# A change to a kernel

A Trainium2 kernel in raw Bass. Each change is traced through the code before it is run; then its result is given, and at the end why.

## The inputs

From the reference program:

~~~python
D_MODEL = 1024
BATCH = 1
SEQ = 256
DEPTH = 2
GRID_W = 64
CTX_LEN = 256
RWKV_HEADS = 8
RWKV_HEAD_DIM = 64
RWKV_WIDTH = RWKV_HEADS * RWKV_HEAD_DIM
DECAY_LORA = 64
AAA_LORA = 64
GATE_LORA = 128
N_DIR = 2
GN_EPS = 64e-5
MLA_HEADS = 8
QK_NOPE = 64
QK_ROPE = 32
QK_HEAD = QK_NOPE + QK_ROPE
V_HEAD = 64
MLA_WIDTH = MLA_HEADS * V_HEAD
Q_LORA = 384
KV_LORA = 128
ROPE_AXIS = QK_ROPE // 2
ROPE_THETA = 10000.0
Q_BLOCK = 128
FNO_GROUPS = 8
FNO_GROUP_DIM = 64
FNO_WIDTH = FNO_GROUPS * FNO_GROUP_DIM
N_BRANCH = 3
N_RWKV_IN = 3 * RWKV_WIDTH + N_DIR * DECAY_LORA + N_DIR * AAA_LORA + GATE_LORA
N_MLA_IN = Q_LORA + KV_LORA + QK_ROPE
N_IN = N_RWKV_IN + N_MLA_IN + FNO_WIDTH + N_BRANCH * D_MODEL
IN_SPLITS = (N_RWKV_IN, N_RWKV_IN + N_MLA_IN, N_RWKV_IN + N_MLA_IN + FNO_WIDTH)
FFN_HIDDEN = ((8 * D_MODEL + 3 * 256 - 1) // (3 * 256)) * 256
RMS_EPS = 1e-6
kernel_name = "hybrid_rwkv7_mla_fnet_dit_block"
~~~

The reference program's inputs, by name, type and shape:

~~~text
x: float32 [1, 256, 1024]
c: float32 [1, 1024]
ctx: float32 [1, 256, 1024]
c_ctx: float32 [1024]
w_mod: float32 [2, 1024, 6144]
b_mod: float32 [2, 6144]
g_norm1: float32 [2, 1024]
w_in: float32 [2, 1024, 6048]
mu_prev: float32 [2, 1920]
mu_next: float32 [2, 1920]
w0: float32 [2, 2, 512]
w2: float32 [2, 2, 64, 512]
a0: float32 [2, 2, 512]
a2: float32 [2, 2, 64, 512]
k_k: float32 [2, 512]
k_a: float32 [2, 512]
r_k: float32 [2, 8, 64]
g2: float32 [2, 128, 512]
gn_w: float32 [2, 512]
gn_b: float32 [2, 512]
w_rwkv_o: float32 [2, 512, 1024]
g_cq: float32 [2, 384]
g_ckv: float32 [2, 128]
w_uq: float32 [2, 384, 768]
w_ukv: float32 [2, 128, 1024]
g_qn: float32 [2, 96]
g_kn: float32 [2, 96]
w_mla_o: float32 [2, 512, 1024]
w_fno: float32 [2, 512, 1024]
w_out: float32 [2, 1024, 1024]
g_norm2: float32 [2, 1024]
w_ffn_in: float32 [2, 1024, 5632]
w_ffn_out: float32 [2, 2816, 1024]
~~~

## The kernel

This version passes the check below. Parts that the changes do not touch are left out, as marked.

~~~python
from contextlib import ExitStack
import concourse.bass as bass
import numpy as np
from concourse import mybir
FP32 = mybir.dt.float32
FP32R = mybir.dt.float32r
ACT = mybir.ActivationFunctionType
ALU = mybir.AluOpType
AX = mybir.AxisListType
P = 128
D = 1024
DT = D // P
SEQ = 256
CTX = 256
TOK = CTX + SEQ
DEPTH = 2
GRID_W = 64
HEADS = 8
HD = 64
PAIRS = HEADS // 2
WIDTH = HEADS * HD
# ... lines 22 to 25 left out
QK_NOPE, QK_ROPE = 64, 32
QK = QK_NOPE + QK_ROPE
VH = 64
# ... lines 29 to 37 left out
RMS_EPS = 1e-6
# ... lines 39 to 43 left out
SLOTS = 3
SLOT = 2048
CHUNKS = 3
CHUNK_W = SLOT // 2
# ... lines 48 to 56 left out
def shape_constants():
# ... lines 58 to 63 left out
    pick = np.zeros((PAIRS, 2, HD, HEADS))
    for g in range(HEADS):
        pick[g // 2, g % 2, :, g] = 1.0
    pick = pick.reshape(PAIRS, P, HEADS)
# ... lines 68 to 76 left out
    cos, sin = np.ones((QK, SEQ)), np.zeros((QK, SEQ))
# ... lines 78 to 93 left out
        earlier = (lambda a, b: a < b) if d == 0 else (lambda a, b: a > b)
# ... lines 95 to 112 left out
        self.base = 0
        self.made = 0
        Signal.every.append(self)
    def mark(self, ins):
        self.made += Signal.trips
        return ins.then_inc(self.sem, 1)
# ... lines 119 to 134 left out
def build_in(ctx, nc, ins, out):
    def sb(name, shape):
        return ctx.enter_context(nc.sbuf_tensor(name, shape, FP32))
    def sig(name):
        return Signal(ctx, nc, name)
    X = sb("X", [P, DT, TOK])
    ident = sb("ident", [P, P])
    ones = sb("ones", [P, P])
# ... lines 143 to 147 left out
    pick = sb("pick", [QK, 4 * HEADS])
# ... lines 149 to 159 left out
    g_head = sb("g_head", [QK, 2])
# ... lines 161 to 165 left out
    BANK = ctx.enter_context(nc.psum_tensor("BANK", [P, 8, 512], FP32))
    arena = (nc.sbuf_base + 63) // 64 * 64
    arena_n = (nc.sbuf_usable_end - arena) // 64 * 16
    def place(name, at, n, dtype=FP32):
        return nc.alloc_sbuf_tensor_at(name, [P, n], dtype, offset=arena + 4 * at)[:]
    def parts(name, at, tiles, n=TOK):
        return [place(f"{name}_{x}", at + i * tiles * n, tiles * n, FP32R).rearrange("p (k t) -> p k t", t=n)
                for i, x in enumerate(("high", "low"))]
    WORK0 = SLOTS * SLOT
    RING = place("RING", 0, SLOTS * SLOT).rearrange("p (s n) -> p s n", s=SLOTS)
    H0 = arena_n - 2 * DT * TOK
    W0 = H0 - 2 * CHUNKS * CHUNK_W
    WORK_N = arena_n - WORK0
    WORK = place("WORK", WORK0, WORK_N)
    HS = parts("H", H0, DT)
    WS2 = parts("W", W0, CHUNKS, CHUNK_W)
    def carve(mem, at, *shape):
        n = 1
        for s in shape:
            n *= s
        flat = mem[:, at:at + n]
        if len(shape) == 1:
            return flat
        names = "abcd"[:len(shape)]
        return flat.rearrange(f"p ({' '.join(names)}) -> p {' '.join(names)}",
                              **{k: s for k, s in zip(names[1:], shape[1:])})
    def v(name, i):
        at = VEC_AT[name][0] + i
        return vec[:, at:at + 1]
    slot_full = [ctx.enter_context(nc.semaphore(f"slot_full_{s}")) for s in range(SLOTS)]
    slot_used = sig("slot_used")
    ring = {"next": 0}
    class Loads:
# ... lines 199 to 224 left out
        def arrived(self, pe, i):
            n = self.first + i
            pe.wait_ge(slot_full[n % SLOTS], 16 * (n // SLOTS + 1))
            return self.view(i)
    class Chunks:
# ... lines 230 to 260 left out
        def arrived(self, pe, c):
            if c >= self.early:
                pe.wait_ge(*low_ready(c + 1 - self.early))
            return self.part(0, c), self.part(1, c)
        def high_ahead(self, act, before=None):
# ... lines 266 to 270 left out
        def low_ahead(self, dve, before=None):
# ... lines 272 to 286 left out
    pe_sig, act_sig, dve_sig, pool_sig = sig("pe_step"), sig("act_step"), sig("dve_step"), sig("pool_step")
    rows_turned = sig("rows_turned")
    turned_out = sig("turned_out")
    squares = sig("squares")
    sums = sig("sums")
    inverse_rms = sig("inverse_rms")
    scaled = sig("scaled")
    h_ready = sig("h_ready")
    product = sig("product")
    evacuated = sig("evacuated")
    first_cut = sig("first_cut")
    gate_ready = sig("gate_ready")
    merged = sig("merged")
# ... lines 300 to 335 left out
        def _(pool):
            nc.gpsimd.memset(ones[:], 1.0)
            pool_sig.mark(nc.gpsimd.memset(pick[:], 0.0))
            pool.wait_ge(*pool_sig(1))
            nc.gpsimd.memset(pick[:, 2 * HEADS - 1:2 * HEADS], 1.0)
        @block.tensor
        def _(pe):
            pe.wait_ge(consts_in, 16 * 11)
            for k in range(DT):
                for t in range(4):
                    last = nc.tensor.transpose(BANK[:, k, t * P:(t + 1) * P], tokens_in[:, t, k * P:(k + 1) * P], ident[:])
                rows_turned.mark(last)
            pe.wait_ge(*turned_out(1))
            rows_turned.mark(nc.tensor.transpose(BANK[:, 0, 0:2 * DT], c_rows, ident[0:2 * DT, 0:2 * DT]))
        @block.vector
        def _(dve):
            for k in range(DT):
                dve.wait_ge(*rows_turned(k + 1))
                turned_out.mark(nc.vector.tensor_copy(X[:, k], BANK[:, k]))
            dve.wait_ge(*act_sig(2))
            nc.vector.tensor_tensor(SILU_C[1], silu_c[:], SILU_C[0].bitcast(FP32), ALU.subtract)
        @block.scalar
        def _(act):
            act.wait_ge(*rows_turned(DT + 1))
            act_sig.mark(nc.scalar.activation(silu_c[:].rearrange("p k s -> p s k"),
                                              BANK[:, 0, 0:2 * DT].rearrange("p (s k) -> p s k", s=2), ACT.Silu))
            act.wait_ge(*act_sig(1))
            act_sig.mark(nc.scalar.activation(SILU_C[0], silu_c[:], ACT.Copy))
# ... lines 364 to 370 left out
            def _(sp):
                w.issue(sp, ahead)
# ... lines 373 to 410 left out
            def _(act):
                for c in range(CHUNKS):
                    w.high(act, c)
                for g in range(GROUPS):
                    for c in range(4):
                        w.high(act, 4 * g + c + CHUNKS)
                    act.wait_ge(*slot_used(4 * g + 4))
                    if g >= 4:
                        act.wait_ge(*turned_out(g - 3))
                    evacuated.mark(nc.scalar.activation(mod_rows[0:2, g % 4], BANK[0:2, 4 + g % 4], ACT.Copy))
# ... lines 421 to 446 left out
    def norm(scale, shift, t0, ahead, save=False):
        n = TOK - t0
        sq = carve(WORK, 0, DT, TOK)
# ... lines 450 to 454 left out
            def _(act):
                for k in range(DT):
                    squares.mark(nc.scalar.activation(sq[:, k, t0:], X[:, k, t0:], ACT.Square))
                ahead.high_ahead(act)
                act.wait_ge(*dve_sig(2))
                inverse_rms.mark(nc.scalar.activation(rms[:, t0:], rms[:, t0:], ACT.Sqrt))
                for i, (k, s) in enumerate(cells):
                    a, b = s * CTX, (s + 1) * CTX
                    act.wait_ge(*scaled(i + 1))
                    gate_ready.mark(nc.scalar.activation(HS[0][:, k, a:b], sq[:, k, a:b], ACT.Identity, bias=shift[:, k, s:s + 1]))
# ... lines 465 to 502 left out
            def _(pool):
                for i, (k, s) in enumerate(cells):
                    if i % 3 == 2:
                        a, b = s * CTX, (s + 1) * CTX
                        pool.wait_ge(*gate_ready(i + 1))
                        pool_sig.mark(nc.gpsimd.tensor_scalar(sq[:, k, a:b], sq[:, k, a:b], shift[:, k, s:s + 1], None, ALU.add))
                        pool.wait_ge(*pool_sig(i // 3 + 1))
                        evacuated.mark(nc.gpsimd.tensor_tensor(HS[1][:, k, a:b], sq[:, k, a:b], HS[0][:, k, a:b].bitcast(FP32), ALU.subtract))
            @block.sync
            def _(sp):
                if save:
                    sp.wait_ge(*h_ready(len(cells) - len(cells) // 3))
                    sp.wait_ge(*evacuated(len(cells) // 3))
                    for x in range(2):
                        sp.dma_start(H_DRAM[x], HS[x].bitcast(FP32).rearrange("p k t -> p (k t)")).then_inc(h_saved, 16)
# ... lines 518 to 526 left out
            def _(sp):
                w.issue(sp)
                sp.wait_ge(h_saved, 32 * (l + 1))
            @block.tensor
            def _(pe):
                product.count(pe)
                for m in range(1, Z_TILES):
                    wm = w.arrived(pe, m)
                    if m >= 4:
                        pe.wait_ge(*evacuated(m - 3))
                    for k in range(DT):
                        last = product3(BANK[:, m % 4], [x[:, k] for x in wm], [x[:, k] for x in HS], k == 0, k == DT - 1)
                    product.mark(last)
            @block.scalar
            def _(act):
                for c in range(CHUNKS):
                    w.high(act, c)
                for m in range(Z_TILES):
                    act.wait_ge(*product(m + 1))
                    first_cut.mark(nc.scalar.activation(Z[:, m], BANK[:, m % 4], ACT.Copy, scale=mu_self[:, m:m + 1]))
                    w.high(act, m + CHUNKS)
# ... lines 548 to 571 left out
    def features():
# ... lines 573 to 577 left out
        with stage() as block:
            @block.gpsimd
            def _(pool):
                for x in range(2):
                    high_ready.mark(nc.gpsimd.memset(gate_w[:, x], 0.0))
                pool_sig.mark(nc.gpsimd.memset(chunk_start, 1.0))
                pool.wait_ge(*pool_sig(1))
                pool_sig.mark(nc.gpsimd.memset(chunk_start.rearrange("p (c t) -> p c t", t=CHUNK)[:, :, 0:1], 0.0))
                for j in range(PAIRS):
                    for d in range(NDIR):
                        pool.wait_ge(*h_ready(NDIR * j + d + 1))
                        nc.gpsimd.tensor_tensor(KD[d][:, j], KD[d][:, j], Z[:, Z_K + j], ALU.mult)
# ... lines 590 to 606 left out
            def _(pe):
# ... lines 608 to 612 left out
                for x, z in enumerate((Z_W, Z_A)):
# ... lines 614 to 622 left out
                    if x == 0:
                        pe.wait_ge(*inverse_rms(1))
# ... lines 625 to 627 left out
            def _(dve):
# ... lines 629 to 635 left out
                dve.wait_ge(*first_cut(1))
# ... lines 637 to 639 left out
                dve.wait_ge(*pool_sig(2))
                c = 1
                for d in range(NDIR):
                    for j in range(PAIRS):
                        dve.wait_ge(*gate_ready(NDIR * j + d + 1))
# ... lines 645 to 648 left out
                for j in range(PAIRS):
                    dve.wait_ge(*merged(j + 1))
# ... lines 651 to 653 left out
                for j in range(PAIRS):
                    for d in range(NDIR):
                        dve.wait_ge(*gate_ready(NDIR * PAIRS + NDIR * j + d + 1))
                        h_ready.mark(nc.vector.tensor_scalar(KD[d][:, j], BB[d][:, j], v("k_a", j), ka_rest[:, j:j + 1], ALU.mult, ALU.add))
                        dve.wait_ge(*h_ready(NDIR * j + d + 1))
# ... lines 659 to 666 left out
        for i, (mem, at, end) in enumerate(free):
# ... lines 668 to 725 left out
        def _(sp):
            for s in scan_signals:
                sp.sem_inc(s.sem, 1)
                s.made += 1
    Signal.end_stage()
    NL = LEVELS - 1
# ... lines 732 to 737 left out
    def scan(context_y):
# ... lines 739 to 751 left out
        def at_step(s, i, k=1, n=0):
            return s.sem, s.base + k * i + n
# ... lines 754 to 761 left out
        with stage() as block:
# ... lines 763 to 793 left out
            def _(act):
# ... lines 795 to 811 left out
                def step(i, need_y, more):
# ... lines 813 to 826 left out
                    for l in range(1, LEVELS):
                        for d in range(NDIR):
                            act.wait_ge(*at_step(s_x1[d], i, NL, l))
                            cols = slice(0, HD) if l < NL else first_half(d)
# ... lines 831 to 854 left out
            def _(dve):
# ... lines 856 to 878 left out
                def step(i, need_y, more):
# ... lines 880 to 902 left out
                    for l in range(1, LEVELS):
                        for d in range(NDIR):
# ... lines 905 to 909 left out
                            else:
                                for h in range(2):
                                    rows, cols = of_head(h, first_half(d)), later_half(d)
# ... lines 913 to 945 left out
            def _(pe):
# ... lines 947 to 961 left out
                def step(i, need_y, more):
                    for d in range(NDIR):
                        bank = 4 * d
# ... lines 965 to 1047 left out
    TILES = PAIRS * TOK
    OR0 = WORK0 + F0 + 3 * TILES + TOK * 2
    O_R = parts("o_rwkv", OR0, PAIRS)
    def rwkv_output(l, t0, ahead):
# ... lines 1052 to 1057 left out
        with stage() as block:
            @block.sync
            def _(sp):
                ahead.start(sp, SLOTS)
                for x in range(2):
                    sp.dma_start(HS[x].bitcast(FP32).rearrange("p k t -> p (k t)"), H_DRAM[x]).then_inc(h_back, 16)
                sp.wait_ge(h_back, 32 * (l + 1))
            @block.tensor
            def _(pe):
                for j in range(PAIRS):
                    sums.mark(nc.tensor.matmul(BANK[:, j, 0:n], head_ones[:], Y[:, j, t0:], start=True, stop=True))
                for j in range(PAIRS):
                    pe.wait_ge(*scaled(j + 1))
                    product.mark(nc.tensor.matmul(BANK[:, 4 + j, 0:n], head_ones[:], A1[:, j, t0:], start=True, stop=True))
                for j in range(PAIRS):
                    pe.wait_ge(*squares(j + 1))
# ... lines 1074 to 1077 left out
                for j in range(PAIRS):
                    pe.wait_ge(*evacuated(j + 1))
                    product.mark(nc.tensor.matmul(BANK[:, 4 + j, 0:n], g2_sb[:, j * P:(j + 1) * P], Z[:, Z_G, t0:], start=True, stop=True))
                pe.wait_ge(*inverse_rms(1))
# ... lines 1082 to 1084 left out
            def _(act):
                for j in range(PAIRS):
                    act.wait_ge(*dve_sig(3 * j + 3))
                    squares.mark(nc.scalar.activation(A2[:, j, t0:], Y[:, j, t0:], ACT.Square))
                act.wait_ge(*merged(1))
                inverse_rms.mark(nc.scalar.activation(head_rows[:, 0:n], head_rows[:, 0:n], ACT.Sqrt))
                for j in range(PAIRS):
                    act.wait_ge(*gate_ready(j + 1))
                    high_ready.mark(nc.scalar.activation(O_R[0][:, j, t0:], A4[:, j, t0:], ACT.Copy))
            @block.vector
            def _(dve):
                c = 0
                for j in range(PAIRS):
# ... lines 1098 to 1102 left out
                    dve.wait_ge(*sums(j + 1))
                    dve_sig.mark(nc.vector.scalar_tensor_tensor(Y[:, j, t0:], BANK[:, j, 0:n], -1.0 / HD, Y[:, j, t0:], ALU.mult, ALU.add))
                c = 3 * PAIRS
                for j in range(PAIRS):
                    dve.wait_ge(*product(j + 1))
                    evacuated.mark(nc.vector.tensor_tensor(A3[:, j, t0:], BANK[:, 4 + j, 0:n], Z[:, Z_V + j, t0:], ALU.mult))
                dve.wait_ge(*sums(PAIRS + 1))
# ... lines 1110 to 1113 left out
                for j in range(PAIRS):
                    dve.wait_ge(*h_ready(j + 1))
# ... lines 1116 to 1121 left out
                    dve.wait_ge(*product(PAIRS + j + 1))
# ... lines 1123 to 1127 left out
    ZM = carve(WORK, 0, 5, TOK)
    QH = carve(WORK, 5 * TOK, HEADS, TOK)
    KHD = carve(WORK, (5 + HEADS) * TOK, HEADS, TOK)
    VT = carve(WORK, (5 + 2 * HEADS) * TOK, 4, WIDTH)
# ... lines 1132 to 1135 left out
    M1 = OR0 - WORK0 + 2 * TILES
    MT = carve(WORK, M1, 4, TOK)
# ... lines 1138 to 1147 left out
    def mla_project(l, w, ahead):
        groups = (((3,), KV_LORA, "g_ckv"), ((2, 0, 1), Q_LORA, "g_cq"))
        sq = carve(WORK, 5 * TOK, 6, TOK)
        with stage() as block:
            @block.sync
            def _(sp):
                w.issue(sp, ahead)
            @block.tensor
            def _(pe):
                def sum_group(g, first):
                    tiles = groups[g][0]
                    for i, m in enumerate(tiles):
                        pe.wait_ge(*squares(first + i + 1))
                        last = nc.tensor.matmul(BANK[:, 5 + g], ones[:], sq[:, m], start=(i == 0), stop=(i == len(tiles) - 1))
                    sums.mark(last)
                for c, m in enumerate(MLA_ORDER):
                    wm = w.arrived(pe, c)
                    rows = P if m < 4 else QK_ROPE
# ... lines 1166 to 1173 left out
            def _(act):
                def root(g):
                    act.wait_ge(*merged(g + 1))
                    inverse_rms.mark(nc.scalar.activation(sq[:, 4 + g], sq[:, 4 + g], ACT.Sqrt))
                for c in range(CHUNKS):
                    w.high(act, c)
                for c, m in enumerate(MLA_ORDER):
                    rows = P if m < 4 else QK_ROPE
                    act.wait_ge(*product(c + 1))
                    if m < 4:
                        squares.mark(nc.scalar.activation(sq[:, m], BANK[:, m], ACT.Square))
                    evacuated.mark(nc.scalar.activation(ZM[0:rows, m], BANK[0:rows, m], ACT.Copy))
                    w.high(act, c + CHUNKS)
                    if c == 2:
                        root(0)
                root(1)
            @block.vector
            def _(dve):
                def scale(g):
                    tiles, _, gname = groups[g]
                    dve.wait_ge(*inverse_rms(g + 1))
                    for m in tiles:
                        dve.wait_ge(*evacuated(MLA_ORDER.index(m) + 1))
                        nc.vector.scalar_tensor_tensor(ZM[:, m], ZM[:, m], v(gname, m % 3), sq[:, 4 + g], ALU.mult, ALU.mult)
                for c in range(4):
                    w.low(dve, c)
                for g, (_, width, _) in enumerate(groups):
                    dve.wait_ge(*sums(g + 1))
                    dve_sig.mark(nc.vector.tensor_scalar(sq[:, 4 + g], BANK[:, 5 + g], 1.0 / width, RMS_EPS, ALU.mult, ALU.add))
                    dve.wait_ge(*dve_sig(g + 1))
                    merged.mark(nc.vector.reciprocal(sq[:, 4 + g], sq[:, 4 + g]))
                    if g == 0:
# ... lines 1206 to 1314 stand in the diff
        U = len(units)
        keys = lambda u: TOK if units[u][1] * P >= CTX else CTX
        PR = lambda u: MT[:, u % 2]
        PTR = lambda u: MT[:, 2 + u % 2]
        stat = carve(WORK, M1 + 4 * TOK, 3, 2 * len(units) + 1)
        SCORES = (0, 1, 6, 7)
        with stage() as block:
            @block.sync
            def _(sp):
                ahead.start(sp, len(ahead.sources))
            @block.tensor
            def _(pe):
                for u in range(-2, U + 2):
                    if u + 2 < U:
                        h, q = units[u + 2]
                        if u + 2 >= 4:
                            pe.wait_ge(*squares(u - 1))
                        product.mark(nc.tensor.matmul(BANK[:, SCORES[(u + 2) % 4], 0:keys(u + 2)], QH[0:QK, h, q * P:(q + 1) * P],
                                                      KHD[0:QK, h, 0:keys(u + 2)], start=True, stop=True))
                    if u >= 2:
                        h, q = units[u - 2]
                        rows = slice((h % 2) * VH, (h % 2 + 1) * VH)
                        pe.wait_ge(*turned_out(u - 1))
                        if u >= 4:
                            pe.wait_ge(*evacuated(u - 3))
                        n = keys(u - 2) // P
                        for k in range(n):
                            last = nc.tensor.matmul(BANK[rows, 4 + u % 2, 0:P], VT[:, k, h * VH:(h + 1) * VH], PTR(u - 2)[:, k * P:(k + 1) * P],
                                                    start=(k == 0), stop=(k == n - 1))
                        sums.mark(last)
                    if 1 <= u <= U:
                        pe.wait_ge(*scaled(u))
                        if u >= 3:
                            pe.wait_ge(*turned_out(u - 2))
                        for k in range(keys(u - 1) // P):
                            last = nc.tensor.transpose(BANK[:, 2 + (u - 1) % 2, k * P:(k + 1) * P], PR(u - 1)[:, k * P:(k + 1) * P], ident[:])
                        rows_turned.mark(last)
            @block.vector
            def _(dve):
                c = 0
                for u in range(-1, U + 2):
                    if 1 <= u <= U:
                        dve.wait_ge(*squares(u))
                        c += 1
                        dve_sig.mark(nc.vector.reciprocal(stat[:, 2, 2 * u - 1:2 * u], stat[:, 2, 2 * u - 2:2 * u - 1]))
                        dve.wait_ge(*dve_sig(c))
                        scaled.mark(nc.vector.tensor_scalar(PR(u - 1)[:, 0:keys(u - 1)], PR(u - 1)[:, 0:keys(u - 1)], stat[:, 2, 2 * u - 1:2 * u], None, ALU.mult))
                    if u + 1 < U:
                        dve.wait_ge(*product(u + 2))
# ... lines 1364 to 1370 stand in the diff
                        dve.wait_ge(*sums(u - 1))
                        o = [x[rows, h // 2, q * P:(q + 1) * P] for x in O_M]
                        high_ready.mark(nc.vector.tensor_copy(o[0], BANK[rows, 4 + u % 2, 0:P]))
                        dve.wait_ge(*high_ready(u - 1))
                        evacuated.mark(nc.vector.tensor_tensor(o[1], BANK[rows, 4 + u % 2, 0:P], o[0].bitcast(FP32), ALU.subtract))
            @block.scalar
            def _(act):
                for u in range(U + 1):
                    if u < U:
# ... lines 1380 to 1387 stand in the diff
                            act.wait_ge(*sums(u - 2))
                        turned_out.mark(nc.scalar.activation(PTR(u - 1)[:, 0:keys(u - 1)], BANK[:, 2 + (u - 1) % 2, 0:keys(u - 1)], ACT.Copy))
        Signal.end_stage()
    ZF = carve(WORK, TILES, PAIRS, TOK)
    UF = carve(WORK, 2 * TILES, PAIRS, 4, 2 * P)
    OF0 = 4 * TILES
    O_F = parts("o_fourier", WORK0 + OF0, PAIRS)
    assert OF0 + 2 * TILES <= OM1
    dft_feature = carve(WORK, M1, 2 * P)
    dft_token = carve(WORK, M1 + 2 * P, 2, 2 * SEQ)
    def fourier_weights(l):
        wi = ins["w_in"][l]
        return Chunks([k_tiles(wi, C_FNO, C_FNO + 256), k_tiles(wi, C_FNO + 256, C_FNO + 512)],
                      [(m // 2, 0, DT, (m % 2) * P, P) for m in range(PAIRS)], lambda c: product(c + 1))
    def fourier(l, t0, w, ahead):
        n = TOK - t0
        tiles = list(range(t0 // P, 4))
        with stage() as block:
            @block.sync
            def _(sp):
                sp.dma_start(dft_feature, ins["dft_feature"]).then_inc(dft_in, 16)
                sp.dma_start(dft_token, ins["dft_token"].rearrange("(t p) n -> p t n", p=P)).then_inc(dft_in, 16)
                w.issue(sp, ahead)
            @block.tensor
            def _(pe):
                for m in range(PAIRS):
                    wm = w.arrived(pe, m)
                    for k in range(DT):
                        last = product3(BANK[:, m, 0:n], [x[:, k] for x in wm], [x[:, k, t0:] for x in HS], k == 0, k == DT - 1)
# ... lines 1417 to 1419 left out
                for m in range(PAIRS):
                    pe.wait_ge(*evacuated(m + 1))
                    for t in tiles:
                        if i >= 4:
                            pe.wait_ge(*turned_out(i - 3))
# ... lines 1425 to 1427 left out
                for m in range(PAIRS):
                    for s in range(t0 // CTX, 2):
                        pe.wait_ge(*turned_out(len(tiles) * m + 2 * (s - t0 // CTX) + 2))
                        if i >= 4:
                            pe.wait_ge(*scaled(i - 3))
# ... lines 1433 to 1440 left out
            def _(act):
                for c in range(PAIRS):
                    w.high(act, c)
                for m in range(PAIRS):
                    act.wait_ge(*product(m + 1))
                    evacuated.mark(nc.scalar.activation(ZF[:, m, t0:], BANK[:, m, 0:n], ACT.Copy))
                i = 0
                for m in range(PAIRS):
                    for t in tiles:
                        act.wait_ge(*rows_turned(i + 1))
# ... lines 1451 to 1454 left out
            def _(dve):
# ... lines 1456 to 1458 left out
                for m in range(PAIRS):
                    for s in range(t0 // CTX, 2):
                        dve.wait_ge(*sums(i + 1))
# ... lines 1462 to 1483 left out
    def merge(l, t0, w, ahead):
# ... lines 1485 to 1489 left out
        with stage() as block:
            @block.sync
            def _(sp):
                w.issue(sp, ahead)
            @block.tensor
            def _(pe):
                for i, (mm, b) in enumerate(steps):
                    for m in range(2):
                        u = 2 * i + m
                        wg = w.arrived(pe, 3 * i + m)
                        if i > 0:
                            pe.wait_ge(*gate_ready(u - 1))
# ... lines 1502 to 1505 left out
                    for m in range(2):
                        u = 2 * i + m
                        if i > 0:
                            pe.wait_ge(*scaled(u - 1))
# ... lines 1510 to 1514 left out
            def _(act):
                for c in range(CHUNKS):
                    w.high(act, c)
                for i, (mm, b) in enumerate(steps):
                    for m in range(2):
# ... lines 1520 to 1522 left out
                        if u >= 2:
                            act.wait_ge(*scaled(u - 1))
                            if adds(i) and steps[i - 1][1] > 0:
                                act.wait_ge(*pool_sig(adds(i - 1) + m + 1))
                        gate_ready.mark(nc.scalar.activation(gate(u), BANK[:, m, 0:n], ACT.Sigmoid))
                    if b == 2:
                        for m in range(2):
                            act.wait_ge(*pool_sig(adds(i) + m + 1))
# ... lines 1531 to 1534 left out
            def _(dve):
                for c in range(CHUNKS):
                    w.low(dve, c)
                for i, (mm, b) in enumerate(steps):
                    for m in range(2):
                        w.low(dve, 3 * (i + 1) + m)
                    for m in range(2):
                        u = 2 * i + m
                        dve.wait_ge(*gate_ready(u + 1))
                        dve.wait_ge(*product(u + 1))
                        if b == 0:
                            if mm > 0:
                                dve.wait_ge(*h_ready(2 * (mm - 1) + m + 1))
# ... lines 1548 to 1550 left out
                    if b == 2:
                        for m in range(2):
                            dve.wait_ge(*merged(2 * mm + m + 1))
# ... lines 1554 to 1558 left out
            def _(pool):
                for i, (mm, b) in enumerate(steps):
                    for m in range(2):
                        u = 2 * i + m
                        if b > 0:
                            pool.wait_ge(*scaled(u + 1))
                            if b > 1:
                                pool.wait_ge(*pool_sig(adds(i) - 2 + m + 1))
                            pool_sig.mark(nc.gpsimd.tensor_tensor(total(m), total(m), gate(u), ALU.add))
# ... lines 1568 to 1578 left out
    def project_out(l, t0, w, ahead):
        n = TOK - t0
        with stage() as block:
            @block.sync
            def _(sp):
                w.issue(sp, ahead)
            @block.tensor
            def _(pe):
                for m in range(DT):
                    wm = w.arrived(pe, m)
                    for k in range(DT):
                        last = product3(BANK[:, m, 0:n], [x[:, k] for x in wm], [x[:, k, t0:] for x in MERGE], k == 0, k == DT - 1)
                    product.mark(last)
            @block.scalar
            def _(act):
                for c in range(DT):
                    w.high(act, c)
            @block.vector
            def _(dve):
                for c in range(CHUNKS):
                    w.low(dve, c)
                for m in range(DT):
                    dve.wait_ge(*product(m + 1))
                    add_to_stream(dve, m, m, 2, t0, evacuated.mark)
                    w.low(dve, m + CHUNKS)
# ... lines 1604 to 1614 left out
    def ffn_in(l, t0, w, ahead):
        n = TOK - t0
        tile = lambda u: FTMP[:, u % 2, 0:n]
        with stage() as block:
            @block.sync
            def _(sp):
                w.issue(sp, ahead)
            @block.tensor
            def _(pe):
                pe_sig.count(pe)
                for u in range(FT):
                    for g in range(2):
# ... lines 1627 to 1629 left out
                        if u >= 2:
                            pe.wait_ge(*(gate_ready if g == 0 else scaled)(u - 1))
# ... lines 1632 to 1635 left out
            def _(act):
                for c in range(CHUNKS):
                    w.high(act, c)
                for u in range(FT):
                    act.wait_ge(*pe_sig(u + 1))
                    w.high(act, 2 * u + CHUNKS)
                    if u >= 2:
                        act.wait_ge(*evacuated(u - 1))
                    gate_ready.mark(nc.scalar.activation(tile(u), BANK[:, u % 2, 0:n], ACT.Silu))
                    w.high(act, 2 * u + 1 + CHUNKS)
                    act.wait_ge(*scaled(u + 1))
# ... lines 1647 to 1649 left out
            def _(dve):
                for c in range(CHUNKS):
                    w.low(dve, c)
                for u in range(FT):
                    w.low(dve, 2 * u + CHUNKS)
                    dve.wait_ge(*gate_ready(u + 1))
                    dve.wait_ge(*product(u + 1))
                    scaled.mark(nc.vector.tensor_tensor(tile(u), tile(u), BANK[:, 2 + u % 2, 0:n], ALU.mult))
                    w.low(dve, 2 * u + 1 + CHUNKS)
                    dve.wait_ge(*merged(u + 1))
# ... lines 1660 to 1667 left out
    def ffn_out(l, t0, w, ahead):
        n = TOK - t0
        with stage() as block:
            @block.sync
            def _(sp):
                w.issue(sp, ahead)
            @block.tensor
            def _(pe):
                for k in range(FT):
                    wk = w.arrived(pe, k)
                    for m in range(DT):
                        last = product3(BANK[:, m, 0:n], [x[:, 0, m * P:(m + 1) * P] for x in wk], [x[:, k, t0:] for x in HID],
                                        k == 0, k == FT - 1)
                        if k == FT - 1:
                            product.mark(last)
                    if k < FT - 1:
                        slot_used.mark(last)
            @block.scalar
            def _(act):
                for c in range(FT):
                    w.high(act, c)
                if ahead:
                    ahead.high_ahead(act, w)
            @block.vector
            def _(dve):
                for c in range(FT):
                    w.low(dve, c)
                for m in range(DT):
                    dve.wait_ge(*product(m + 1))
                    add_to_stream(dve, m, m, 5, t0, evacuated.mark)
                if ahead:
                    ahead.low_ahead(dve, w)
# ... lines 1700 to 1725 left out
    with stage() as block:
        @block.tensor
        def _(pe):
            for b in range(4):
                for q in range(4):
                    t, k = b // 2, (b % 2) * 4 + q
                    last = nc.tensor.transpose(BANK[:, b, q * P:(q + 1) * P], X[:, k, CTX + t * P:CTX + (t + 1) * P], ident[:])
                rows_turned.mark(last)
        @block.vector
        def _(dve):
            for b in range(4):
                dve.wait_ge(*rows_turned(b + 1))
                turned_out.mark(nc.vector.tensor_copy(result[:, b // 2, (b % 2) * 512:(b % 2 + 1) * 512], BANK[:, b]))
        @block.sync
        def _(sp):
            sp.wait_ge(*turned_out(4))
            sp.dma_start(out[0].rearrange("(t p) d -> p t d", p=P), result).then_inc(out_stored, 16)
            sp.wait_ge(out_stored, 16)
# ... lines 1744 to 1757 left out
~~~

## The check

Each version is built for the chip and then run in the instruction-level simulator with its race detector on. The run must end, and the outputs must be finite and agree with the reference within bounds. A version can fail by a data race, a semaphore race, a deadlock, NaN or inf, wrong values, a read of memory that it has not written, or a refusal by the build. The simulator fills memory that was never written with NaN and refuses most reads of bytes that still belong to an earlier tile.

## Change 1, to the kernel above

~~~diff
--- before.py
+++ after.py
@@ -1206,109 +1206,145 @@
                         w.low(dve, 4)
                     scale(g)
         Signal.end_stage()
+    key_scaled, key_roped = sig("key_scaled"), sig("key_roped")
+    Q_SCALE = carve(WORK, M1 + 4 * TOK + 256, 2, HEADS, 4)
     def mla_heads(l, tq, loads):
-        units = [("k", h) for h in range(HEADS)] + [("q", h) for h in range(HEADS)]
-        U = len(units)
+        U = 2 * HEADS
+        is_q = lambda u: u >= HEADS
         cos, sin = rope[:, 0:SEQ], rope[:, SEQ:2 * SEQ]
         rotate = rope[:, 2 * SEQ:]
-        dst = lambda u: (QH if units[u][0] == "q" else KHD)[0:QK, units[u][1]]
+        ROPE = slice(QK_NOPE, QK)
         sq = lambda u: MT[0:QK, u % 2]
-        roots = MT[0:U, 2]
-        spread = WORK[0:U, M1 + 4 * TOK:M1 + 4 * TOK + U * QK].rearrange("p (u n) -> p u n", n=QK)
-        assert WORK0 + M1 + 4 * TOK + U * QK <= W0
-        tmp = lambda u: MT[0:QK, 3 + u % 2, 0:SEQ] if u % 2 == 0 else MT[0:QK, 3, SEQ:]
+        k_rope = MT[ROPE, 2]
+        turned = lambda h: MT[0:QK, 3, h % 2 * SEQ:(h % 2 + 1) * SEQ]
+        inverse = carve(WORK, M1 + 4 * TOK, U, 4)
+        q_tiles = slice(tq // P, 4)
+        assert WORK0 + M1 + 4 * TOK + 320 <= W0
+        V_BANKS = (1, 2, 4, 5)
         with stage() as block:
+            @block.tensor
+            def _(pe):
+                def project(u):
+                    h = u % HEADS
+                    if u >= 3:
+                        pe.wait_ge(*evacuated(u - 2))
+                    if is_q(u):
+                        w = loads.arrived(pe, 1 + h // 4)
+                        for k in range(3):
+                            last = nc.tensor.matmul(BANK[0:QK, u % 3, tq:], w[:, k, (h % 4) * QK:(h % 4 + 1) * QK], ZM[:, k, tq:],
+                                                    start=(k == 0), stop=(k == 2))
+                    else:
+                        w = loads.arrived(pe, 0)
+                        last = nc.tensor.matmul(BANK[0:QK_NOPE, u % 3], w[:, 0, h * P:h * P + QK_NOPE], ZM[:, 3], start=True, stop=True)
+                    product.mark(last)
+                def sum_squares(u):
+                    if u == 0:
+                        pe.wait_ge(*act_sig(3))
+                    pe.wait_ge(*squares(u + 1))
+                    if u == HEADS:
+                        pe.wait_ge(*dve_sig(1))
+                    for t in range(tq // P if is_q(u) else 0, 4):
+                        last = nc.tensor.matmul(BANK[:, 3, u * 4 + t:u * 4 + t + 1], sq(u)[:, t * P:(t + 1) * P], ones[0:QK, 0:1], start=True, stop=True)
+                    sums.mark(last)
+                pe.wait_ge(*act_sig(1))
+                turned_out.mark(nc.tensor.matmul(BANK[ROPE, 6, 0:SEQ], rotate[ROPE, ROPE], k_rope[:, CTX:], start=True, stop=True))
+                for u in range(HEADS + 1):
+                    if u < HEADS:
+                        project(u)
+                    if u >= 1:
+                        sum_squares(u - 1)
+                for h in range(HEADS + 1):
+                    if h < HEADS:
+                        project(HEADS + h)
+                    if h >= 1:
+                        if h == 1:
+                            pe.wait_ge(*inverse_rms(1))
+                        if h >= 3:
+                            pe.wait_ge(*key_scaled(h - 2))
+                        for t in range(4):
+                            last = nc.tensor.matmul(BANK[0:QK, 4 + (h - 1) % 2, t * P:(t + 1) * P], inverse[:, h - 1, t:t + 1].to_broadcast([P, QK]), ident[:],
+                                                    start=True, stop=True)
+                        merged.mark(last)
+                        sum_squares(HEADS + h - 1)
+                        if h >= 3:
+                            pe.wait_ge(*gate_ready(h - 1))
+                        elif h == 1:
+                            pe.wait_ge(*gate_ready(1))
+                        pe.wait_ge(*evacuated(HEADS + h))
+                        turned_out.mark(nc.tensor.matmul(BANK[0:QK, 6 + (h - 1) % 2, 0:SEQ], rotate, QH[0:QK, h - 1, CTX:], start=True, stop=True))
+                w = loads.arrived(pe, 0)
+                wv = w[:, 0].rearrange("p (h n) -> p h n", h=HEADS)[:, :, QK_NOPE:]
+                for t, bank in enumerate(V_BANKS):
+                    pe.wait_ge(*(evacuated(U - 2 + t) if t < 2 else key_scaled(HEADS - 3 + t)))
+                    rows_turned.mark(nc.tensor.matmul(BANK[:, bank].rearrange("p (h n) -> p h n", h=HEADS), ZM[:, 3, t * P:(t + 1) * P], wv,
+                                                      start=True, stop=True))
+            @block.scalar
+            def _(act):
+                act.wait_ge(*first_cut(1))
+                act_sig.mark(nc.scalar.activation(k_rope, KHD[ROPE, 0], ACT.Copy, scale=g_head[ROPE, 1:2]))
+                for x in range(2):
+                    act_sig.mark(nc.scalar.activation(sq(x)[ROPE], KHD[ROPE, 0], ACT.Square))
+                for u in range(U):
+                    h = u % HEADS
+                    t = tq if is_q(u) else 0
+                    rows = slice(0, QK if is_q(u) else QK_NOPE)
+                    act.wait_ge(*product(u + 1))
+                    if u >= 2:
+                        act.wait_ge(*sums(u - 1))
+                    squares.mark(nc.scalar.activation(sq(u)[rows, t:], BANK[rows, u % 3, t:], ACT.Square))
+                    out, g = (QH, 0) if is_q(u) else (KHD, 1)
+                    evacuated.mark(nc.scalar.activation(out[rows, h, t:], BANK[rows, u % 3, t:], ACT.Copy, scale=g_head[rows, g:g + 1]))
+                    if u == HEADS - 1:
+                        act.wait_ge(*dve_sig(2))
+                        inverse_rms.mark(nc.scalar.activation(inverse[:, 0:HEADS], inverse[:, 0:HEADS], ACT.Sqrt))
+                act.wait_ge(*dve_sig(4))
+                inverse_rms.mark(nc.scalar.activation(Q_SCALE[:, 0, :, q_tiles], inverse[:, HEADS:, q_tiles], ACT.Sqrt, scale=1.0 / QK))
+                for t, bank in enumerate(V_BANKS):
+                    act.wait_ge(*rows_turned(t + 1))
+                    slot_used.mark(nc.scalar.activation(VT[:, t], BANK[:, bank], ACT.Copy))
+            @block.vector
+            def _(dve):
+                mean = lambda cols: BANK[:, 3, 4 * cols.start:4 * cols.stop].rearrange("p (u t) -> p u t", t=4)
+                first_cut.mark(nc.vector.tensor_copy(KHD[ROPE, 0], ZM[0:QK_ROPE, 4]))
+                dve.wait_ge(*turned_out(1))
+                gate_ready.mark(nc.vector.tensor_tensor(turned(0)[ROPE], BANK[ROPE, 6, 0:SEQ], sin[ROPE], ALU.mult))
+                dve.wait_ge(*sums(HEADS))
+                dve_sig.mark(nc.vector.tensor_scalar(inverse[:, 0:HEADS], mean(slice(0, HEADS)), 1.0 / QK, RMS_EPS, ALU.mult, ALU.add))
+                dve.wait_ge(*dve_sig(1))
+                dve_sig.mark(nc.vector.reciprocal(inverse[:, 0:HEADS], inverse[:, 0:HEADS]))
+                for h in range(HEADS):
+                    dve.wait_ge(*merged(h + 1))
+                    dve.wait_ge(*key_roped(h + 1))
+                    key_scaled.mark(nc.vector.tensor_tensor(KHD[0:QK, h], KHD[0:QK, h], BANK[0:QK, 4 + h % 2], ALU.mult))
+                    dve.wait_ge(*turned_out(h + 2))
+                    if h >= 2:
+                        dve.wait_ge(*pool_sig(2 * h - 1))
+                    elif h == 0:
+                        dve.wait_ge(*h_ready(2))
+                    gate_ready.mark(nc.vector.tensor_tensor(turned(h), BANK[0:QK, 6 + h % 2, 0:SEQ], sin, ALU.mult))
+                dve.wait_ge(*sums(U))
+                dve_sig.mark(nc.vector.tensor_scalar(inverse[:, HEADS:, q_tiles], mean(slice(HEADS, U))[:, :, q_tiles], 1.0 / QK, RMS_EPS, ALU.mult, ALU.add))
+                dve.wait_ge(*dve_sig(3))
+                dve_sig.mark(nc.vector.reciprocal(inverse[:, HEADS:, q_tiles], inverse[:, HEADS:, q_tiles]))
+                dve.wait_ge(*inverse_rms(2))
+                nc.vector.tensor_scalar(Q_SCALE[:, 1, :, q_tiles], Q_SCALE[:, 0, :, q_tiles], -1.0, None, ALU.mult)
             @block.gpsimd
             def _(pool):
-                h_ready.mark(nc.gpsimd.memset(spread, 0.0))
+                pool.wait_ge(*act_sig(3))
+                pool.wait_ge(*gate_ready(1))
+                h_ready.mark(nc.gpsimd.tensor_tensor(k_rope[:, CTX:], k_rope[:, CTX:], cos[ROPE], ALU.mult))
                 pool.wait_ge(*h_ready(1))
-                h_ready.mark(nc.gpsimd.affine_select(out=spread, in_=spread, compare_op=ALU.not_equal, fill=1.0, base=0,
-                                                     pattern=[[-1, 2 * HEADS], [0, QK]], channel_multiplier=1))
-                for u in range(U):
-                    pool.wait_ge(*gate_ready(u + 1))
-                    pool_sig.mark(nc.gpsimd.tensor_tensor(dst(u)[:, CTX:], dst(u)[:, CTX:], cos, ALU.mult))
-                    pool.wait_ge(*pool_sig(2 * u + 1))
-                    pool_sig.mark(nc.gpsimd.tensor_tensor(dst(u)[:, CTX:], dst(u)[:, CTX:], tmp(u), ALU.add))
-            @block.tensor
-            def _(pe):
-                for u in range(U + 1):
-                    if u < U:
-                        kind, h = units[u]
-                        if u >= 2:
-                            pe.wait_ge(*evacuated(u - 1))
-                        if kind == "q":
-                            w = loads.arrived(pe, 1 + h // 4)
-                            for k in range(3):
-                                last = nc.tensor.matmul(BANK[0:QK, u % 2, tq:], w[:, k, (h % 4) * QK:(h % 4 + 1) * QK], ZM[:, k, tq:],
-                                                        start=(k == 0), stop=(k == 2))
-                        else:
-                            w = loads.arrived(pe, 0)
-                            last = nc.tensor.matmul(BANK[0:QK_NOPE, u % 2], w[:, 0, h * P:h * P + QK_NOPE], ZM[:, 3], start=True, stop=True)
-                        product.mark(last)
-                    if u >= 1:
-                        pe.wait_ge(*squares(u))
-                        t = tq if units[u - 1][0] == "q" else 0
-                        sums.mark(nc.tensor.matmul(BANK[0:U, 2, t:], pick[:, U - u:2 * U - u], sq(u - 1)[:, t:],
-                                                   start=(u == 1), stop=(u == U)))
-                w = loads.arrived(pe, 0)
-                wv = w[:, 0].rearrange("p (h n) -> p h n", h=HEADS)[:, :, QK_NOPE:]
-                for t in range(4):
-                    rows_turned.mark(nc.tensor.matmul(BANK[:, 4 + t].rearrange("p (h n) -> p h n", h=HEADS), ZM[:, 3, t * P:(t + 1) * P], wv,
-                                                      start=True, stop=True))
-                pe.wait_ge(*inverse_rms(1))
-                pe.wait_ge(*h_ready(2))
-                for u in range(U + 2):
-                    if u < U:
-                        t = tq if units[u][0] == "q" else 0
-                        if u >= 4:
-                            pe.wait_ge(*scaled(u - 3))
-                        merged.mark(nc.tensor.matmul(BANK[0:QK, u % 4, t:], spread[:, u], roots[:, t:], start=True, stop=True))
-                    if u >= 2:
-                        pe.wait_ge(*scaled(u - 1))
-                        if u < 6:
-                            pe.wait_ge(*slot_used(4))
-                        else:
-                            pe.wait_ge(*gate_ready(u - 5))
-                        turned_out.mark(nc.tensor.matmul(BANK[0:QK, 4 + u % 4, 0:SEQ], rotate, dst(u - 2)[:, CTX:], start=True, stop=True))
-            @block.scalar
-            def _(act):
-                for u in range(U):
-                    kind, h = units[u]
-                    t = tq if kind == "q" else 0
-                    rows = QK if kind == "q" else QK_NOPE
-                    act.wait_ge(*product(u + 1))
-                    if kind == "k":
-                        act.wait_ge(*first_cut(h + 1))
-                    evacuated.mark(nc.scalar.activation(dst(u)[0:rows, t:], BANK[0:rows, u % 2, t:], ACT.Copy))
-                    act.wait_ge(*evacuated(u + 1))
-                    if u >= 2:
-                        act.wait_ge(*sums(u - 1))
-                    squares.mark(nc.scalar.activation(sq(u)[:, t:], dst(u)[:, t:], ACT.Square))
-                act.wait_ge(*dve_sig(2))
-                inverse_rms.mark(nc.scalar.activation(roots, roots, ACT.Sqrt))
-                for t in range(4):
-                    act.wait_ge(*rows_turned(t + 1))
-                    slot_used.mark(nc.scalar.activation(VT[:, t], BANK[:, 4 + t], ACT.Copy))
-            @block.vector
-            def _(dve):
+                h_ready.mark(nc.gpsimd.tensor_tensor(k_rope[:, CTX:], k_rope[:, CTX:], turned(0)[ROPE], ALU.add))
+                pool.wait_ge(*h_ready(2))
                 for h in range(HEADS):
-                    first_cut.mark(nc.vector.tensor_copy(KHD[QK_NOPE:QK, h], ZM[0:QK_ROPE, 4]))
-                dve.wait_ge(*sums(U))
-                dve_sig.mark(nc.vector.tensor_scalar(roots, BANK[0:U, 2], 1.0 / QK, RMS_EPS, ALU.mult, ALU.add))
-                dve.wait_ge(*dve_sig(1))
-                dve_sig.mark(nc.vector.reciprocal(roots, roots))
-                for u in range(U + 2):
-                    if u < U:
-                        t = tq if units[u][0] == "q" else 0
-                        g = 0 if units[u][0] == "q" else 1
-                        dve.wait_ge(*merged(u + 1))
-                        scaled.mark(nc.vector.scalar_tensor_tensor(dst(u)[:, t:], dst(u)[:, t:], g_head[:, g:g + 1], BANK[0:QK, u % 4, t:],
-                                                                   ALU.mult, ALU.mult))
-                    if u >= 2:
-                        dve.wait_ge(*turned_out(u - 1))
-                        if u >= 4:
-                            dve.wait_ge(*pool_sig(2 * (u - 4) + 2))
-                        gate_ready.mark(nc.vector.tensor_tensor(tmp(u), BANK[0:QK, 4 + u % 4, 0:SEQ], sin, ALU.mult))
+                    key_roped.mark(nc.gpsimd.tensor_copy(KHD[ROPE, h], k_rope))
+                pool.wait_ge(*key_roped(HEADS))
+                for h in range(HEADS):
+                    x = QH[0:QK, h, CTX:]
+                    pool.wait_ge(*gate_ready(h + 2))
+                    pool_sig.mark(nc.gpsimd.tensor_tensor(x, x, cos, ALU.mult))
+                    pool.wait_ge(*pool_sig(2 * h + 1))
+                    pool_sig.mark(nc.gpsimd.tensor_tensor(x, x, turned(h), ALU.add))
         Signal.end_stage()
     def attention(tq, ahead):
         units = [(h, q) for h in range(HEADS) for q in range(tq // P, TOK // P)]
@@ -1364,7 +1400,8 @@
                         c += 1
                         dve_sig.mark(nc.vector.reduce_max(stat[:, 0, u + 1:u + 2], BANK[:, SCORES[(u + 1) % 4], 0:keys(u + 1)], AX.X))
                         dve.wait_ge(*dve_sig(c))
-                        gate_ready.mark(nc.vector.tensor_scalar(stat[:, 1, u + 1:u + 2], stat[:, 0, u + 1:u + 2], -(QK ** -0.5), None, ALU.mult))
+                        h, q = units[u + 1]
+                        gate_ready.mark(nc.vector.tensor_tensor(stat[:, 1, u + 1:u + 2], stat[:, 0, u + 1:u + 2], Q_SCALE[:, 1, h, q:q + 1], ALU.mult))
                     if u >= 2:
                         h, q = units[u - 2]
                         rows = slice((h % 2) * VH, (h % 2 + 1) * VH)
@@ -1380,8 +1417,9 @@
                         act.wait_ge(*gate_ready(u + 1))
                         if u >= 2:
                             act.wait_ge(*rows_turned(u - 1))
+                        h, q = units[u]
                         squares.mark(nc.scalar.activation(PR(u)[:, 0:keys(u)], BANK[:, SCORES[u % 4], 0:keys(u)], ACT.Exp, bias=stat[:, 1, u:u + 1],
-                                                          scale=QK ** -0.5, accum_out=stat[:, 2, 2 * u:2 * u + 1]))
+                                                          scale=Q_SCALE[:, 0, h, q:q + 1], accum_out=stat[:, 2, 2 * u:2 * u + 1]))
                     if u >= 1:
                         act.wait_ge(*rows_turned(u))
                         if u >= 3:
~~~

### Trace

1. Hunks in order.
 - Setup: signals `key_scaled`, `key_roped`; `Q_SCALE` at M1+4·TOK+256, 64 floats.
 - `mla_heads`, definitions: `spread`, `roots`, `tmp` go; `k_rope` (MT rows 64–95, tile 2), `turned` (MT tile 3), `inverse` [128,16,4] arrive.
 - PE: projections in banks 0–2, squared sums in bank 3, broadcasts in 4/5, rotations in 6/7, V in 1, 2, 4, 5.
 - ACT, DVE and Pool: rewritten around `squares`, `evacuated`, `merged`, `gate_ready`, `pool_sig`, `key_scaled`, `key_roped`.
 - `attention`: bias and Exp scale now come from `Q_SCALE`.

2. Placement. `inverse` takes floats 0–63 past M1+4·TOK and `Q_SCALE` 256–319; the assert covers 320. In attention `stat` is 3·(2·32+1) = 195 floats, so it may overwrite `inverse` but stops below 256. `O_M`'s placement is left out and is not guessed at.

3. Key rope start. DVE copies `ZM[0:QK_ROPE, 4]` to `KHD[ROPE, 0]` and marks `first_cut`; ACT waits and writes `k_rope` (act_sig 1) and the ROPE rows of sq(0), sq(1) (2, 3). PE waits `act_sig(1)` and rotates into bank 6 rows 64–95; DVE waits `turned_out(1)` and writes `turned(0)[ROPE]`. Could Pool change `k_rope` while PE reads it? `pool.wait_ge(*gate_ready(1))` follows that matmul. Could Pool overwrite the raw `KHD[ROPE, 0]` before ACT squares it? `pool.wait_ge(*act_sig(3))` stands first. Its mult, add and copies are separated by h_ready(1) and h_ready(2).

4. Squares for keys write rows 0–63 only, yet the sum contracts 96. Are rows 64–95 written? Units 0–7 alternate sq(0)/sq(1), and both ROPE halves exist before `pe.wait_ge(*act_sig(3))` passes. Unit 8 is the first to overwrite rope rows in sq(0): ACT waits sums(7), so unit 6 has been summed; unit 9 waits sums(8), so unit 7 has. Unit 15 waits sums(14), covering unit 13.

5. Banks 0–2. project(3) waits evacuated(1), unit 0's copy; project(15) waits evacuated(13), unit 12. ACT's Square reads the same bank too: PE has already met squares(2) in sum_squares(1) before project(3), so both reads are finished.

6. Bank 3. Each unit writes four one-column outputs at 4u+t with `start=True`. The Trainium skill's PSUM page says such a start clears bits over the bank, not data, and these columns do not accumulate, so older sums survive. Does DVE's read of columns 0–31 collide with unit 8's writes? `if u == HEADS: pe.wait_ge(*dve_sig(1))` closes it. The second read waits sums(16), after which no bank-3 write remains. For tq=256 only t=2, 3 are written for queries, and `q_tiles` reads just those.

7. Broadcast. With lhsT = inverse column repeated 96 times and rhs = `ident`, out[m,n] = inverse[n], which is the token wanted. It is an FP32 stationary with free step 0 and partitions from dim 0. `inverse` keys go tensor_scalar, wait dve_sig(1), reciprocal, ACT waits dve_sig(2), Sqrt, PE waits inverse_rms(1). Bank reuse: h=3 writes bank 4 after key_scaled(1), key 0's read; h=8 writes bank 5 after key_scaled(6), key 5. DVE's multiply needs `KHD` rows 0–63 as well: merged(1) follows inverse_rms(1), issued by ACT after evacuated(8). PE has also waited evacuated(7) by project(9) and evacuated(8) by project(10). Rows 64–95 are held by `key_roped(h + 1)`.

8. Query rotation. At h=1 PE waits gate_ready(1) for bank 6, then evacuated(9), unit 8, and marks turned_out(2). At h=2 bank 7 is fresh. h=3 waits gate_ready(2), query 0's read; h=8 waits gate_ready(7), query 5 in bank 7. DVE's head h waits turned_out(h+2), the same count. Is the wait `pool_sig(2 * h - 1)` too low for `turned(h)`? Head h−2's add is increment 2h−2, so 2h−1 is one beyond: head 2 waits for 3, which includes head 0's add and head 1's cos product. That product needs gate_ready(3), made in DVE's h=1 trip, so no cycle forms. For h=0, `h_ready(2)` covers Pool's read of `turned(0)[ROPE]`; turned(1) has no earlier reader.

9. Pool on QH: gate_ready(h+2) implies PE's rotation has read QH; the add waits pool_sig(2h+1), as the GPSIMD page's warning about consecutive Pool instructions demands.

10. Deadlock run. PE h=1: project(9), inverse_rms(1) (ACT after u=7, on dve_sig(2), on sums(8), already marked), merged(1), sum_squares(8), turned_out(2). DVE h=0 needs merged(1), key_roped(1), turned_out(2), h_ready(2): all reachable. PE h=3 needs key_scaled(1) and gate_ready(2), both from DVE h=0. PE h=8 needs gate_ready(7), from DVE h=5, which needs pool_sig(9) and turned_out(7). DVE's tail needs sums(16); ACT's tail needs dve_sig(4); DVE then needs inverse_rms(2). No loop appears.

11. V. Bank 1's last unit is 13, needing evacuated(14) = U−2; bank 2's is 14, needing 15. Bank 4's last key is 6, key_scaled(7); bank 5's is 7, key_scaled(8). The waits give exactly these. `slot_used` still receives four marks from ACT, so its stage count is unchanged.

12. Removed waits. The old `slot_used(4)` wait guarded banks 4–7 after V; V now comes last. `spread` and its Pool work vanish along with their readers.

13. Arithmetic. g is applied before rotation for both sides, and the per-token inverse commutes with rotation. Keys receive it in `key_scaled`. For queries, Sqrt(inverse/QK) is inverse-RMS times QK^-0.5; partition = query token and column = tile q, matching the score matmul's output rows. The bias is max times the negated positive scale. Is ACT's pointer scale legal with Copy? `scale=mu_self[:, m:m + 1]` already does so, and the ScalarE page allows [128,1] scales; `g_head[rows]` starts on the input's partitions.

14. Across the stage: DVE's unmarked last write of `Q_SCALE[:, 1]` is read only after the stage's block ends. In attention `h, q` are reassigned before `rows` uses them.

15. Weighing: no fault found. The riskiest access is reuse of `turned(0)` by DVE and Pool, closed by `dve.wait_ge(*h_ready(2))` and `pool_sig(2 * h - 1)`. The residue is the hidden placement of `O_M` and the builder's view of the step-0 stationary operand. The forecast is a pass.

Verdict before the run: it passes the check (chance of passing: 83 in 100).

### Result

The version passed the check. It also gave the right result on a Trainium2 chip.

## Why change 1 passed

A near version failed with a data race:

~~~text
RaceCondition: Serialization hazard (Pool instruction with Q7 core 0 reading SBUF partitions 64-79 then Pool instruction with Q7 core 4 reading SBUF partitions 64-79): the earlier instruction is Pool instruction #188 and engine Pool is only synchronized with Pool instructions through #181 when the current instruction issues; two Q7 cores both reading, or both writing, the same 16 SBUF partitions at the same time can corrupt data and hang the Pool engine (seen on trn2 hardware). Make the Pool engine wait for the earlier instruction's completion before it issues the current one.
Earlier instruction:
[cut]
~~~

From that version to this one:

~~~diff
--- before.py
+++ after.py
@@ -1339,4 +1339,5 @@
                 for h in range(HEADS):
                     key_roped.mark(nc.gpsimd.tensor_copy(KHD[ROPE, h], k_rope))
+                pool.wait_ge(*key_roped(HEADS))
                 for h in range(HEADS):
                     x = QH[0:QK, h, CTX:]
~~~

The weak spot is Pool's change of start partition. The eight `key_roped.mark(nc.gpsimd.tensor_copy(KHD[ROPE, h], k_rope))` instructions start at partition 64, so Q7 core 0 serves 64–79. The next Pool work, on `x = QH[0:QK, h, CTX:]`, starts at 0, so core 4 serves 64–79. The tensors differ, so no data dependency orders the two.

The deciding rule is in the message: two Q7 cores must not read, or write, the same 16 partitions at once. The GPSIMD page supplies the background: consecutive Pool instructions are no barrier between cores.

`pool.wait_ge(*key_roped(HEADS))` makes all eight copies complete before the first cos product. The near version lacks only that line. There Pool first waits `gate_ready(2)`; DVE marks it after `key_roped(1)`, which covers only the first copy. The message's #181 and #188 are seven apart, likely the first and eighth copies. The message names core 0, then core 4, on 64–79, exactly this shift. The wait adds no cycle, since the copies depend on nothing later in Pool's stream.

The trace in hindsight. The forecast was right, but the trace never tested the line that decides the case. Step 3 ends the copies with "separated by h_ready(1) and h_ready(2)" and step 9 begins Pool's `QH` work at `gate_ready(h+2)`; neither looks at the move from start 64 to start 0, nor quotes `pool.wait_ge(*key_roped(HEADS))`. Step 15 ranks `turned(0)` as riskiest instead.

One reason in the trace is false: step 9 says that the GPSIMD page's warning demands `pool_sig(2h+1)` before the add. The cos product and the add both start at partition 0, so each Q7 core reads only what it wrote itself, and that warning is about partitions that a different core wrote. The wait itself stands in the code as step 9 says.

Steps 8 and 10 did carry the ordering and deadlock checks, and their counts hold. The pass settles step 15's doubts on `O_M`'s placement and the step-0 stationary operand for this build. Step 14 rests on the left-out stage code.

To carry over. When a change puts consecutive Pool instructions on operands with different start partitions, map each Q7 core from its own start and require a completion wait where two cores meet the same 16 partitions, even if the tensors differ.
